# A change to a kernel

A Trainium2 kernel in raw Bass. Each change is traced through the code before it is run; then its result is given, and at the end why.

## The inputs

From the reference program:

~~~python
D_MODEL = 1024
BATCH = 1
SEQ = 256
DEPTH = 1
F32 = jnp.float32
EPS = 1e-6
PLE_DIM = 256
A_HEADS = 8
A_HEAD_DIM = 64
A_WIDTH = A_HEADS * A_HEAD_DIM
MOBA_BLOCK = 256
MOBA_TOPK = 3
MOBA_QCHUNK = 16
SSD_D_INNER = D_MODEL
SSD_HEAD_DIM = 64
SSD_HEADS = SSD_D_INNER // SSD_HEAD_DIM
SSD_GROUPS = 2
SSD_D_STATE = 128
SSD_CONV = 4
SSD_CHUNK = 256
SSD_CONV_DIM = SSD_D_INNER + 2 * SSD_GROUPS * SSD_D_STATE
MOE_GROUPS = 4
MOE_EXPERTS_PER_GROUP = 4
MOE_EXPERTS = MOE_GROUPS * MOE_EXPERTS_PER_GROUP
MOE_TOPK = 2
MOE_D_FF = 512
OFF_Q = 0
OFF_K = OFF_Q + A_WIDTH
OFF_V = OFF_K + A_WIDTH
OFF_Z = OFF_V + A_WIDTH
OFF_XBC = OFF_Z + SSD_D_INNER
OFF_DT = OFF_XBC + SSD_CONV_DIM
OFF_GA = OFF_DT + SSD_HEADS
OFF_GB = OFF_GA + D_MODEL
IN_DIM = OFF_GB + D_MODEL
HEAD_DIM = 64
QBLOCK = 128
EPS_2 = 1e-5
SWA_HEADS = 8
SWA_KV_HEADS = 2
SWA_WINDOW = 128
DIFF_HEADS = 4
NSA_HEADS = 8
NSA_KV_HEADS = 2
CMP_BLOCK = 32
CMP_STRIDE = 16
CMP_HIDDEN = 256
SEL_BLOCK = 64
SEL_TOPN = 16
def setup_inputs(seed=0):
    out = dict(first_inputs(seed))
    for name, value in second_inputs(seed + 1).items():
        if name != "x":
            out[name + "_2"] = value
    return out
def setup_inputs(seed=0):
    import zlib
    import numpy as np
    out = dict(_drawn_inputs(seed))
    spreads = {}
    factors = {'d_skip': 3.87,
     'ssd_norm_g': 2.725,
     'b_rg': 64.0,
     'b_re': 7.096,
     'b_in_2': 4.597,
     'sinks_2': 6.363,
     'diff_lambda_2': 5.271,
     'diff_subln_g_2': 2.838,
     'cmp_pos_2': 8.0,
     'cmp_b1_2': 40.077,
     'cmp_b2_2': 31.769,
     'router_b_2': 5.079,
     'exp_b1_2': 8.0,
     'exp_b2_2': 8.0,
     'ffn_norm_g': 3.987}
    for name, (base, spread) in spreads.items():
        noise = np.random.default_rng([zlib.crc32(name.encode()), seed]).standard_normal(out[name].shape)
        drawn = base * np.exp(spread * noise) if base else spread * noise
        out[name] = jnp.asarray(drawn.astype(out[name].dtype))
    for name, factor in factors.items():
        out[name] = (out[name] * factor).astype(out[name].dtype)
    return out
~~~

## The kernel

This version passes the check below. Parts that the changes do not touch are left out, as marked.

~~~python
from contextlib import ExitStack
import numpy as np
P = 128
T = 256
NT = T // P
D = 1024
KD = D // P
RING = 6
PASS = 4
SLOT = 4096
BIG = 1e30
R_BIG = 12484
def layouts():
    w1 = dict(q=0, k=512, v=1024, z=1536, xbc=2560, dt=4096, ga=4112, gb=5136)
    w2 = dict(qa=0, kva=512, qb=768, kb=1280, vb=1792, qc=2304, kvc=2816, kvw=3328, gn=3584, gm=3608)
    return w1, w2
def build(nc, a):
# ... lines 18 to 21 left out
    U32 = mybir.dt.uint32
    ACT = mybir.ActivationFunctionType
    AX = mybir.AxisListType
    W1, W2 = layouts()
    NE1, NE2 = 16, 32
    ctx = ExitStack()
    with ctx:
        sems = {}
        def sem(name):
            if name not in sems:
                sems[name] = ctx.enter_context(nc.semaphore(name))
            return sems[name]
        def sb(name, cols, dt=F32, parts=P):
            return ctx.enter_context(nc.sbuf_tensor(name, [parts, cols], dt))[:, :]
        ring = sb("ring", RING * SLOT)
        X = sb("x_resid", NT * D).rearrange("p (t n) -> p t n", t=NT)
        XT = sb("x_T", KD * T).rearrange("p (k t) -> p k t", k=KD)
# ... lines 39 to 42 left out
        r_at = sb("r_at", 2048)
        PT = r_at.rearrange("p (b m q) -> p b m q", b=2, m=8)
        AT = r_at.rearrange("p (k t) -> p k t", k=KD)
        ident = sb("ident", P)
        DM = sb("dist_causal", 512).rearrange("p (t k) -> p t k", t=2)
# ... lines 48 to 55 left out
        iota = sb("iota", P)
        io32 = iota[:, 0:32]
        ones = sb("ones", 256)
# ... lines 59 to 61 left out
        eps = sb("eps", 2)
        dtb, alog, dsk = sb("dt_bias_b", 16), sb("a_log_b", 16), sb("d_skip_b", 16)
        rb1, rb2 = sb("router_bias1", 20), sb("router_bias2", 32)
        snk, nsnk = sb("sinks_b", 8), sb("neg_sinks_b", 8)
        lamv = sb("lambda_b", 256)
        sub_g = sb("subln_b", P)
# ... lines 68 to 74 stand in the diff
        wgn = r_wsm.rearrange("p (k n) -> p k n", k=KD)
        st = sb("stats", 84)
        rt_s = sb("route", 228)
        comb0 = sb("combine", NT * 33).rearrange("p (t e) -> p t e", t=NT)
        comb = comb0[:, :, 1:33]
        rank = sb("rank", NT * 33).rearrange("p (t e) -> p t e", t=NT)
        sizes = sb("sizes", 34, mybir.dt.int32)
        r_big = sb("r_big", R_BIG)
# ... lines 83 to 113 left out
        ACC = take(2048).rearrange("p (t n) -> p t n", t=2)
        b1q = r_big[:, 0:1024].rearrange("p (b n) -> p b n", b=2)
        HIDT = r_big[:, 1024:3072].rearrange("p (b n) -> p b n", b=2)
# ... lines 117 to 124 stand in the diff
        YS = r_at[:, 0:1024]
        XG = r_at[:, 1024:2048].rearrange("p (k s) -> p k s", k=KD)
# ... lines 127 to 161 left out
        slots_of = r_u[:, 1024:1536]
        pairs = ctx.enter_context(nc.psum_tensor("pairs", [P, 4096], F32))[:, :]
        ps = [pairs[:, 1024 * i:1024 * i + 1024] for i in range(4)]
# ... lines 165 to 220 left out
        n1_exp, n2_exp = NE1, 2 * NE2
# ... lines 222 to 224 left out
        steps = {}
        seq = []
        def step(name, *names):
            for nm in (name,) + names:
                steps[nm] = len(seq)
                seq.append(nm)
        step("vec", "xt0", "xt1", "q", "k", "md0", "v", "md1", "z0", "md2", "z1", "md3", "x0", "md6",
# ... lines 232 to 245 stand in the diff
                                 qc="qc", kvc="kc", kvs="vsl", kvw="vwn", cw0="c0", cw1="c0", w2o0="no0", w2o1="no1")
# ... lines 247 to 252 left out
        def done_value(name):
            n = steps[name] + 1
            return n if steps[name] < n_s1 else n + 3 * n1_exp
        base_pd2 = len(seq) + 3 * n1_exp
        PD = sem("products_done")
        pair_free = [sem("pair0_free"), sem("pair1_free")]
        gate_free, up_free = sem("gate_psum_free"), sem("up_psum_free")
        slot_loaded = [sem(f"slot{i}_loaded") for i in range(RING)]
        def pair(name):
            return ps[steps[name] % 2]
# ... lines 263 to 300 left out
        def fill_range(c, part):
            at = 4 * (c - n_att1 - 1) + 2 * part
# ... lines 303 to 311 left out
        nm_s = st[:, 0:8].rearrange("p (b h) -> p b h", b=2)
        rs_s = st[:, 8:16].rearrange("p (b h) -> p b h", b=2)
        es_s = st[:, 16:24].rearrange("p (b h) -> p b h", b=2)
# ... lines 315 to 325 stand in the diff
        H4 = P // 4
        def size_of(eng, e):
            return eng.value_load(sizes[0:1, bass.ds(e + 1, 1)], min_val=0, max_val=3)
# ... lines 329 to 334 left out
        def in_turn(eng, size, body, widths=(32, 64, 128, 256)):
# ... lines 336 to 471 left out
        def _(pool):
            cnt = [0]
            def link(ins):
                cnt[0] += 1
                ins.then_inc(sem("pool_step"), 1)
                pool.wait_ge(sem("pool_step"), cnt[0])
# ... lines 478 to 497 left out
            link(g.iota(iota, pattern=[[1, P]], base=0, channel_multiplier=0, allow_small_or_imprecise_dtypes=True))
# ... lines 499 to 506 stand in the diff
            cnt = {}
            def link(ins, name="act_step"):
                cnt[name] = cnt.get(name, 0) + 1
                ins.then_inc(sem(name), 1)
                act.wait_ge(sem(name), cnt[name])
            def products(name):
                act.wait_ge(PD, done_value(name))
            def freed(ins, name):
                ins.then_inc(pair_free[steps[name] % 2], 1)
                act.wait_ge(pair_free[steps[name] % 2], steps[name] // 2 + 1)
            def square_sums(src, dst, nseg, width, scr):
                for t in range(NT):
                    for g in range(nseg):
                        link(s.activation(scr, src[:, t, g * width:(g + 1) * width], ACT.Square,
                                          accum_out=dst[:, t * nseg + g:t * nseg + g + 1]))
            def rms(src, eps_col, name, nseg=1, width=D, scr=None):
                square_sums(src, ss_s, nseg, width, scr)
                link(s.activation(ss_s[:, 0:NT * nseg], ss_s[:, 0:NT * nseg], ACT.Sqrt, bias=eps[:, eps_col:eps_col + 1],
                                  scale=1.0 / width), name)
# ... lines 526 to 530 left out
            def attention(c0, c1):
                for c in range(c0, c1):
# ... lines 533 to 538 left out
                    for h in range(4):
                        ins = s.activation(SC[:, b, h, 0:nk], SC[:, b, h, 0:nk], ACT.Exp, bias=nm_s[:, b, h:h + 1],
                                           accum_out=rs_s[:, b, h:h + 1])
# ... lines 542 to 545 left out
                    rows = 15 if kind == "cmp" else P
                    if c >= 2:
# ... lines 548 to 554 stand in the diff
            link(s.copy(VT, ps[0][:, 0:P]))
# ... lines 556 to 581 left out
            for g, (name, dst) in enumerate(gates):
                act.wait_ge(sem("decay_biased"), g + 1)
                s.activation(Mt[:, g % 2], Mt[:, g % 2], ACT.Exp).then_inc(sem("decay_exp"), 1)
# ... lines 585 to 588 left out
            for t in range(2):
                products(f"mt{t}")
# ... lines 591 to 605 stand in the diff
                    n = min(w, P)
                    act.wait_ge(sem(f"gathered{b}"), e + 1)
                    s.copy(XG[:, :, 0:n], got[:, :, 0:n]).then_inc(sem(f"xg_ready{b}"), 1)
                return body
            def turned(b, half, e, w):
                act.wait_ge(sem(f"hidden_turned{b}"), b * e + (half + 1))
                s.copy(HIDT[:, half, 0:4 * w], ps[2 - b][:, 0:4 * w]).then_inc(sem(f"hiddenT_ready{b}"), 1)
# ... lines 613 to 619 left out
            def outputs_and_picks(b, e, w, pd_down):
                n = 512 if b == 1 and w == H2 else 1024
                if b == 1 or w != T:
                    act.wait_ge(PD, pd_down)
# ... lines 624 to 628 left out
            with looped(act, 0, n1_exp) as e:
                size, size_next = size_of(act, e), size_of(act, e + 1)
                def body(w):
                    act.wait_ge(PD, 3 * e + (n_s1 + 1))
# ... lines 633 to 643 left out
            for h in range(2):
                products(f"pg{h}")
# ... lines 646 to 651 stand in the diff
            rms(X, 1, "rms_ready", scr=XN[:, 0])
            products("qa")
            freed(s.mul(qa, pair("qa"), 0.125), "qa")
            for nm, dst in (("ka", ka), ("ksl", ksl), ("kwn", kwn)):
# ... lines 656 to 679 left out
                if nm == "kwn":
                    products("vwn")
# ... lines 682 to 687 stand in the diff
            products("cT")
            for j in range(2):
                for m in range(2):
                    ins = s.activation(hid[:, j, m], pair("cT")[:, 512 * j + 30 * m:512 * j + 30 * m + 30],
                                       ACT.Gelu_apprx_tanh, bias=VT[:, 124 + 2 * j + m:125 + 2 * j + m])
                    if j and m:
# ... lines 694 to 699 stand in the diff
            attention(n_att1, len(chunks))
# ... lines 701 to 708 left out
                s.activation(gates2[b, h], gates2[b, h], ACT.Sigmoid).then_inc(sem("gates_ready"), 1)
# ... lines 710 to 715 stand in the diff
            act.wait_ge(sem("resid2_ready"), 1)
# ... lines 717 to 731 stand in the diff
                def body(w):
                    rows, n = (H2, 512) if w == H4 else (P, 512) if w == H2 else (P, 1024)
# ... lines 734 to 740 left out
                    rows_of(2, e + 1)(P)
# ... lines 742 to 747 stand in the diff
        def _(dve):
            v = nc.vector
            cnt = {}
            def link(ins, name="dve_step"):
                cnt[name] = cnt.get(name, 0) + 1
                ins.then_inc(sem(name), 1)
                dve.wait_ge(sem(name), cnt[name])
            def flag(name):
                cnt[name] = cnt.get(name, 0) + 1
                dve.sem_inc(sem(name), 1)
            def products(name):
                dve.wait_ge(PD, done_value(name))
            def freed(ins, name):
                ins.then_inc(pair_free[steps[name] % 2], 1)
                dve.wait_ge(pair_free[steps[name] % 2], steps[name] // 2 + 1)
# ... lines 763 to 765 left out
                dve.wait_ge(sem("rms_ready"), n_rms[0])
# ... lines 767 to 965 left out
            for h in range(2):
                products(f"a{h}")
                dve.wait_ge(pair_free[steps[f"ga{h}"] % 2], steps[f"ga{h}"] // 2 + 1)
# ... lines 969 to 976 left out
            for h in range(2):
                products(f"b{h}")
                dve.wait_ge(pair_free[steps[f"gb{h}"] % 2], steps[f"gb{h}"] // 2 + 1)
                freed(v.tensor_tensor(out=gateB[h], in0=two(f"b{h}"), in1=gateB[h], op=ALU.mult), f"b{h}")
                link(v.tensor_tensor(out=halves(MRG1, h), in0=halves(MRG1, h), in1=gateB[h], op=ALU.add), "merged")
                if h == 0:
# ... lines 983 to 988 stand in the diff
            flag("resid_ready")
# ... lines 990 to 1063 stand in the diff
                    for h in range(2):
                        ins = v.scalar_tensor_tensor(out=dst[:, t, 512 * h:512 * h + 512],
                                                     in0=ps[2 + t][:, 512 * h:512 * h + 512],
# ... lines 1067 to 1074 stand in the diff
                    e = 2 * i + k
                    dve.wait_ge(PD, 3 * e + (n_s1 + 1))
                    picks(1, e + 1, 1 - k)
                    dve.wait_ge(PD, 3 * e + (n_s1 + 2))
# ... lines 1079 to 1085 left out
                    dve.sem_inc(sem("sg_free"), 1)
# ... lines 1087 to 1089 left out
            dve.wait_ge(sem("outputs_added1"), n1_exp + 1)
# ... lines 1091 to 1139 left out
            def merge2(b, h):
# ... lines 1141 to 1146 left out
                else:
                    if b == 1:
                        dve.wait_ge(sem("gates_ready"), h + 3)
                    else:
                        dve.wait_ge(pair_free[steps[f"g2{h}"] % 2], steps[f"g2{h}"] // 2 + 1)
# ... lines 1152 to 1167 left out
            branch_rows(1)
# ... lines 1169 to 1216 stand in the diff
                if w == T:
# ... lines 1218 to 1223 left out
                else:
                    rows, n = (H2, 512) if w == H4 else (P, 512) if w == H2 else (P, 1024)
# ... lines 1226 to 1270 left out
        def _(pe):
            mm = nc.tensor.matmul
            def begin(name):
                m = steps[name]
                if m >= 2:
                    pe.wait_ge(pair_free[m % 2], m // 2)
                return ps[m % 2]
# ... lines 1278 to 1283 left out
            def all_free(name):
                for q in range(2):
                    pe.wait_ge(pair_free[q], (steps[name] - q) // 2 + 1)
# ... lines 1287 to 1297 left out
            def lin_N(name, w, xT, n, nk=KD, c0=0, bias=None):
                out = begin(name).rearrange("p (t n) -> p t n", t=NT)
                for t in range(NT):
                    for k in range(nk):
                        ins = mm(out[:, t, 0:n], xT[:, k, P * t:P * t + P], w[:, k, c0:c0 + n], start=(k == 0),
                                 stop=(k == nk - 1 and bias is None))
                    if bias is not None:
                        r, bc = bias
                        ins = mm(out[:, t, 0:n], ones[r:r + 1, 0:P], brow[r:r + 1, bc:bc + n], start=False, stop=True)
                ins.then_inc(PD, 1)
# ... lines 1308 to 1459 left out
            pe.wait_ge(pair_free[steps["yt0"] % 2], steps["yt0"] // 2 + 1)
            pe.wait_ge(pair_free[steps["yt1"] % 2], steps["yt1"] // 2 + 1)
# ... lines 1462 to 1469 left out
            for h in range(2):
                pe.wait_ge(pair_free[steps[f"mt{h}"] % 2], steps[f"mt{h}"] // 2 + 1)
            for h in range(2):
                lin_N(f"wo{h}", slot(I[f"wo{h}"], KD), AT1, 512)
            pe.wait_ge(sem("h2n_ready"), 1)
# ... lines 1475 to 1495 stand in the diff
                pe.wait_ge(slot_loaded[j % RING], load_value)
                w_ = ring[:, (j % RING) * SLOT:(j % RING + 1) * SLOT].rearrange("p (t n) -> p t n", t=KD)
                def body(w):
# ... lines 1499 to 1509 left out
                    ins.then_inc(PD, 1)
# ... lines 1511 to 1545 left out
            def up_of_all(e, buf):
                pe.wait_ge(sem("pickT_ready2"), e + 1)
# ... lines 1548 to 1559 left out
                ins.then_inc(PD, 4)
            def up_slot(j, n, i, size, e, buf):
                pe.wait_ge(slot_loaded[(j + n) % RING], value_of(j + n, i, 6))
                w_ = ring[:, ((j + n) % RING) * SLOT:((j + n) % RING + 1) * SLOT].rearrange("p (t n) -> p t n", t=2)
                def body(w):
                    if w == T:
                        up_of_all(e, buf)
                    else:
# ... lines 1568 to 1585 stand in the diff
                        ins.then_inc(PD, 1)
                    if w == T:
# ... lines 1588 to 1592 left out
                        pe.wait_ge(sem("xg_ready2"), e + 2)
# ... lines 1594 to 1604 left out
            def down_of_all():
# ... lines 1606 to 1611 left out
                pe.drain().then_inc(PD, 2)
            def down_slot(j, half, i, size):
                pe.wait_ge(slot_loaded[(j + half) % RING], value_of(j + half, i, 6))
                w_ = ring[:, ((j + half) % RING) * SLOT:((j + half) % RING + 1) * SLOT].rearrange("p (t n) -> p t n", t=4)
                def body(w):
                    if w == T:
                        down_of_all()
# ... lines 1619 to 1630 stand in the diff
                            per = w // H4
                            x = f // per
                            at = 2 * w * f + w * half
# ... lines 1634 to 1636 left out
                    ins.then_inc(PD, 1)
# ... lines 1638 to 1645 left out
            def gather2(e, buf):
                pe.wait_ge(sem("picked2"), e + 1)
                for k in range(KD):
                    for t in range(NT):
                        ins = mm(ps[1][:, P * k:P * k + P], HT[:, t, P * k:P * k + P], pick[:, buf, t],
                                 start=(t == 0), stop=(t == NT - 1))
                ins.then_inc(sem("gathered2"), 1)
# ... lines 1653 to 1668 left out
                pe.wait_ge(sem("pickT_ready2"), e + 1)
# ... lines 1670 to 1695 left out
                pe.wait_ge(sem("pickT_ready1"), e + 1)
# ... lines 1697 to 1708 left out
                pe.wait_ge(sem("xg_ready2"), e + 1)
# ... lines 1710 to 1720 left out
                pe.wait_ge(sem("xg_ready2"), e + 2)
                turn_picks2(buf)
            def experts1(j0, n):
# ... lines 1724 to 1726 left out
                    expert1(i, par, j0 + 3 * par, e, size_of(pe, e), size_of(pe, e - 1))
# ... lines 1728 to 1734 stand in the diff
                        expert2(i, par, j0 + 6 * par, e, size_of(pe, e))
# ... lines 1736 to 1743 left out
            for nm in ("p0", "p1", "ptr"):
                pe.wait_ge(pair_free[steps[nm] % 2], steps[nm] // 2 + 1)
# ... lines 1746 to 1833 left out
            for h in range(2):
                pe.wait_ge(pair_free[steps[f"nt{h + 2}"] % 2], steps[f"nt{h + 2}"] // 2 + 1)
            for h in range(2):
                lin_N(f"no{h}", slot(J[f"w2o{h}"], KD), AT, 512)
            pe.wait_ge(sem("h3n_ready"), 1)
# ... lines 1839 to 1861 stand in the diff
           "w_out_b", "w_out", "ffn_norm_g", "w_rg", "b_rg", "w_re", "b_re", "w_gate", "w_up", "w_down", "w_ple_proj",
# ... lines 1863 to 1880 left out
~~~

## The check

Each version is built for the chip and then run in the instruction-level simulator with its race detector on. The run must end, and the outputs must be finite and agree with the reference within bounds. A version can fail by a data race, a semaphore race, a deadlock, NaN or inf, wrong values, a read of memory that it has not written, or a refusal by the build. The simulator fills memory that was never written with NaN and refuses most reads of bytes that still belong to an earlier tile.

## Change 1, to the kernel above

~~~diff
--- before.py
+++ after.py
@@ -68,7 +68,8 @@
         cb2 = sb("cmp_b2_b", 64)
         cb2T = sb("cmp_b2_T", 1)
         cw2 = sb("cmp_w2", 4 * 64).rearrange("p (j k n) -> p j k n", j=2, k=2)
-        wr1 = sb("router_w1", KD * 20).rearrange("p (k n) -> p k n", k=KD)
+        r_wr1 = sb("router_w1", KD * 20 + 12)
+        wr1 = r_wr1[:, 0:KD * 20].rearrange("p (k n) -> p k n", k=KD)
         wr2 = sb("router_w2", KD * 32).rearrange("p (k n) -> p k n", k=KD)
         r_wsm = sb("w_small", KD * 24)
         wdt = r_wsm[:, 0:KD * 16].rearrange("p (k n) -> p k n", k=KD)
@@ -117,8 +118,7 @@
         HIDF = HID.rearrange("p b n -> p (b n)")
         HTF = HIDT.rearrange("p b n -> p (b n)")
         GSG = r_big[:, 7168:9216]
-        b2R = r_big[:, 1024:2048]
-        combT = r_big[:, 2048:2304]
+        lgT = r_big[:, 2048:2304]
         pick = r_big[:, 3072:3584].rearrange("p (b t s) -> p b t s", b=2, t=NT)
         tri = r_big[:, 3072:3584].rearrange("p (t k) -> p t k", t=NT)
         pickT = r_big[:, 3584:3840]
@@ -232,14 +232,14 @@
              "x1", "md7", "x2", "dt")
         step("G", "xsT0", "xsT1", "xsT2", "xsT3", "cs", "ot1", "cb0", "ga0", "cb1", "ga1", "cb2", "gb0", "cb3", "gb1")
         step("a0", "a1", "yt0", "yt1", "b0", "md8", "md9", "b1")
-        step("mt0", "mt1", "wo0", "wo1", "ht0", "ht1", "rt1", "hb0", "hb1", "rk1")
+        step("mt0", "mt1", "wo0", "wo1", "ht0", "ht1", "rp1", "hb0", "rt1", "hb1", "rk1")
         n_s1 = len(seq)
         step("p0", "p1", "ptr", "pg0", "pp0", "pg1", "pp1")
         step("md10", "md11", "md4", "md5")
         step("nt0", "nt1", "qa", "ka", "va", "qb", "kb", "vb", "qc", "kc", "ksl", "vsl", "kwn", "vwn", "gn")
         step("c0", "cT", "cc")
         step("bt0", "g20", "bt2", "y00", "y01", "g21", "bt1", "y20", "y21", "y10", "y11")
-        step("nt2", "nt3", "no0", "no1", "h20", "h21", "rt2", "hb2", "hb3", "rk2", "ct", "cb")
+        step("nt2", "nt3", "no0", "no1", "h20", "h21", "rp2", "hb2", "rt2", "hb3", "rk2", "ct")
         last_step_of_item = dict(q="q", k="k", v="v", z0="z0", z1="z1", x0="x0", x1="x1", x2="x2", woa="a1", ga0="ga0",
                                  ga1="ga1", wob0="b0", gb0="gb0", wob1="b1", gb1="gb1", wo0="wo0", wo1="wo1",
                                  pg0="pg0", pg1="pg1", pp="pp1", qa="qa", kva="va", qb="qb", kb="kb", vb="vb",
@@ -315,11 +315,20 @@
         rv_s = st[:, 24:28]
         lam_s = st[:, 28:36]
         ss_s = st[:, 36:52]
-        g8 = st[:, 52:60]
-        m8 = st[:, 60:68]
-        i8 = sb("top_index", 8, U32)
-        f8 = st[:, 68:76]
-        w8 = st[:, 76:84]
+        m16 = st[:, 52:68].rearrange("p (t n) -> p t n", t=NT)
+        i16 = sb("top_index", 16, U32).rearrange("p (t n) -> p t n", t=NT)
+        stackI = sb("stacked_ident", 32)
+        spare = sb("act_spare", 1)
+        f16 = st[:, 68:84].rearrange("p (t n) -> p t n", t=NT)
+        sel = rt_s[:, 0:64].rearrange("p (t e) -> p t e", t=NT)
+        sel_off = rt_s[:, 64:128].rearrange("p (t e) -> p t e", t=NT)
+        lg1 = rt_s[:, 128:168].rearrange("p (t n) -> p t n", t=NT)
+        grp = rt_s[:, 168:184].rearrange("p (t n) -> p t n", t=NT)
+        exps1 = rt_s[:, 184:194].rearrange("p (t n) -> p t n", t=NT)
+        in_grp = rt_s[:, 194:202].rearrange("p (t n) -> p t n", t=NT)
+        wts1 = rt_s[:, 202:208].rearrange("p (n t) -> p n t", t=NT)
+        lg2 = rt_s[:, 128:192].rearrange("p (t n) -> p t n", t=NT)
+        sum2 = rt_s[:, 192:194]
         n_vec, n_small, n_p = 11, 19, 20
         block = ctx.enter_context(nc.Block())
         H2 = P // 2
@@ -499,8 +508,11 @@
             link(g.memset(ones, 1.0))
             link(g.memset(eps[:, 0:1], 1e-6))
             link(g.memset(eps[:, 1:2], 1e-5))
-            link(g.memset(g8, -BIG))
+            link(g.memset(r_wr1[:, KD * 20:KD * 20 + 12], 0.0))
             g.memset(xbcP[:, :, 0:3], 0.0).then_inc(sem("constants_ready"), 1)
+            for name in ("mt1", "no1"):
+                pool.wait_ge(PD, done_value(name))
+                g.memset(YS, 0.0).then_inc(sem("ys_cleared"), 1)
         @block.scalar
         def _(act):
             s = nc.scalar
@@ -548,7 +560,10 @@
                         act.wait_ge(sem("outputs_done"), c - 1)
                     s.copy(PT[0:rows, b, 0:4 * nt], ps[2][0:rows, 0:512 * nt]).then_inc(sem("probsT_ready"), 1)
                     fill_copied(c, 1)
+            def table(func):
+                link(s.activation(spare, eps[:, 0:1], func))
             act.wait_ge(sem("constants_ready"), 1)
+            table(ACT.Sqrt)
             act.wait_ge(sem("x_loaded"), 16)
             rms(X, 0, "rms_ready", scr=XN[:, 0])
             products("vec")
@@ -591,15 +606,15 @@
                 freed(s.copy(AT1[:, 4 * t:4 * t + 4], pair(f"mt{t}")), f"mt{t}")
             act.wait_ge(sem("resid_ready"), 1)
             act.wait_ge(PD, done_value("wo1"))
-            rms(X, 0, "rms_ready", scr=AT.rearrange("p k t -> p (k t)")[:, 0:1024])
+            rms(X, 0, "rms_ready", scr=r_at[:, 1024:2048])
+            table(ACT.Exp)
             def rows_back(names):
                 for t in range(NT):
                     products(names[t])
                     freed(s.copy(HT[:, t], pair(names[t])), names[t])
             rows_back(("hb0", "hb1"))
             act.wait_ge(sem("route_exp"), 1)
-            for t in range(NT):
-                link(s.activation(rt_s[:, 64 * t:64 * t + 5], rt_s[:, 64 * t:64 * t + 5], ACT.Exp), "route_exped")
+            link(s.activation(exps1, exps1, ACT.Exp), "route_exped")
             def rows_of(b, e):
                 got = ps[b - 1].rearrange("p (k s) -> p k s", k=KD)
                 def body(w):
@@ -646,6 +661,7 @@
                 if h:
                     act.wait_ge(sem("ple_added"), 1)
                 freed(s.activation(sg, pair(f"pg{h}"), ACT.Sigmoid), f"pg{h}")
+            table(ACT.Sqrt)
             act.wait_ge(sem("ple_added"), 2)
             rms(X, 0, "rms_ready", scr=XN[:, 0])
             act.wait_ge(sem("x2_ready"), 1)
@@ -682,6 +698,7 @@
                     freed(s.copy(vwn, pair("vwn").rearrange("p (t n) -> p t n", t=2)[:, :, 0:128]), "vwn")
             products("gn")
             freed(s.activation(gts, pair("gn").rearrange("p (t n) -> p t n", t=2)[:, :, 0:24], ACT.Sigmoid), "gn")
+            table(ACT.Gelu_apprx_tanh)
             products("c0")
             link(s.copy(hrow[0:30], pair("c0")[0:30, 0:256]))
             freed(s.copy(hrow[32:62], pair("c0")[32:62, 0:256]), "c0")
@@ -694,6 +711,7 @@
                         freed(ins, "cT")
                     else:
                         link(ins)
+            table(ACT.Exp)
             products("cc")
             act.wait_ge(sem("lambda_sums"), 1)
             link(s.activation(lam_s[:, 0:2], lam_s[:, 0:2], ACT.Exp), "lambda_exp")
@@ -710,6 +728,7 @@
             products("g21")
             act.wait_ge(sem("merged2"), 1)
             freed(s.activation(gates2[2, 1], pair("g21"), ACT.Sigmoid), "g21")
+            table(ACT.Sqrt)
             for t in range(2):
                 products(f"nt{t + 2}")
                 freed(s.copy(AT[:, 4 * t:4 * t + 4], pair(f"nt{t + 2}")), f"nt{t + 2}")
@@ -717,15 +736,15 @@
             b1e = a["exp_b1_2"][0].rearrange("e (q n) -> (e q) n", q=4)
             for par in range(2):
                 act.dma_start(b1q[0:97:32, par], b1e[4 * par:4 * par + 4, :]).then_inc(sem(f"b1_loaded{par}"), 16)
-            act.dma_start(b2R[0:32, :], a["exp_b2_2"][0]).then_inc(sem("b2_loaded"), 16)
+            act.wait_ge(sem("ys_cleared"), 2)
+            act.dma_start(YS[0:32, :], a["exp_b2_2"][0]).then_inc(sem("b2_loaded"), 16)
             act.dma_start(growF, a["final_g_2"].rearrange("(o n) -> o n", o=1).broadcast_to([P, D]))\
                 .then_inc(sem("last_gain_loaded"), 16)
-            rms(X, 1, "rms_ready", scr=AT.rearrange("p k t -> p (k t)")[:, 0:1024])
+            rms(X, 1, "rms_ready", scr=r_at[:, 1024:2048])
+            table(ACT.Exp)
             rows_back(("hb2", "hb3"))
-            for t in range(2):
-                act.wait_ge(sem("route2_exp"), t + 1)
-                link(s.activation(w8[:, 4 * t:4 * t + 4], w8[:, 4 * t:4 * t + 4], ACT.Exp,
-                                  accum_out=rt_s[:, 224 + t:225 + t]), "route2_exped")
+            act.wait_ge(sem("route2_exp"), 1)
+            link(s.activation(lg2, lg2, ACT.Exp), "route2_exped")
             rows_of(2, 0)(P)
             with looped(act, 0, NE2) as e:
                 size = size_of(act, e)
@@ -742,6 +761,7 @@
                     hidden_T2(e, w)
                     outputs_and_picks(2, e, w, 6 * e + (base_pd2 + 6))
                 smallest_first(act, size, body)
+            table(ACT.Sqrt)
             act.wait_ge(sem("moe2_added"), 1)
             rms(X, 1, "rms_ready", scr=XN[:, 0])
         @block.vector
@@ -983,6 +1003,18 @@
                     mod_added(6)
                     mod_added(7)
                     mod_scale(24, 24)
+            def routing_ahead(n, before_all):
+                link(v.memset(rank[:, :, 32:33], -1.0))
+                link(v.memset(rank[:, :, n:n + 1], -1.0))
+                link(v.memset(comb0[:, :, 0:1], before_all))
+                link(v.memset(sizes[0:1, :], 0))
+                link(v.memset(pickT, 0.0))
+                link(v.tensor_scalar(tri, DM, 0.5 * BIG, None, ALU.is_lt))
+            link(v.memset(grp, -BIG))
+            link(v.tensor_tensor(out=stackI, in0=ident[:, 0:32], in1=ident[:, 32:64], op=ALU.add))
+            for q in range(2, 4):
+                link(v.tensor_tensor(out=stackI, in0=stackI, in1=ident[:, 32 * q:32 * q + 32], op=ALU.add))
+            routing_ahead(n1_exp, 0.0)
             for h in range(2):
                 products(f"wo{h}")
                 freed(v.tensor_tensor(out=halves(X, h), in0=two(f"wo{h}"), in1=halves(X, h), op=ALU.add), f"wo{h}")
@@ -990,74 +1022,80 @@
             scale_rows(XN, src=X)
             flag("h2n_ready")
             scaled_T(("ht0", "ht1"), VT[:, 8:16], None, "h2_ready")
-            def route_parts(t):
-                o = 64 * t
-                return rt_s[:, o:o + 8], rt_s[:, o + 12:o + 16], rt_s[:, o + 16:o + 32], rt_s[:, o + 32:o + 36]
-            products("rt1")
-            lg = rt_s[:, 128:168].rearrange("p (t n) -> p t n", t=2)
-            freed(v.tensor_tensor(out=lg, in0=pair("rt1").rearrange("p (t n) -> p t n", t=2)[:, :, 0:20],
-                                  in1=rb1.unsqueeze(1).broadcast_to([P, 2, 20]), op=ALU.add), "rt1")
-            for t in range(2):
-                e_, oh, ev, w_ = route_parts(t)
-                link(v.tensor_copy(g8[:, 0:4], lg[:, t, 0:4]))
-                link(v.max(out=m8, in_=g8))
-                link(v.max_index(out=i8, in_max=m8, in_values=g8))
-                link(v.tensor_copy(f8, i8))
-                link(v.tensor_scalar(oh, io32[:, 0:4], f8[:, 0:1], None, ALU.is_equal))
-                link(v.tensor_scalar(e_[:, 0:4], lg[:, t, 0:4], m8[:, 0:1], None, ALU.subtract))
-                link(v.tensor_scalar(oh, oh, -1.0, BIG, ALU.add, ALU.mult))
-                link(v.tensor_tensor(out=ev.rearrange("p (g e) -> p g e", g=4),
-                                     in0=lg[:, t, 4:20].rearrange("p (g e) -> p g e", g=4),
-                                     in1=oh.unsqueeze(2).broadcast_to([P, 4, 4]), op=ALU.add))
-                link(v.max(out=m8, in_=ev))
-                link(v.max_index(out=i8, in_max=m8, in_values=ev))
-                link(v.tensor_copy(f8, i8))
-                link(v.tensor_tensor(out=e_[:, 4:5], in0=m8[:, 1:2], in1=m8[:, 0:1], op=ALU.subtract))
-                link(v.tensor_copy(w_[:, 0:2], f8[:, 0:2]))
-            flag("route_exp")
-            dve.wait_ge(sem("route_exped"), 2)
-            for t in range(2):
-                e_, oh, ev, w_ = route_parts(t)
-                link(v.tensor_reduce(out=w_[:, 2:3], in_=e_[:, 0:4], axis=AX.X, op=ALU.add))
-                link(v.tensor_scalar(w_[:, 3:4], e_[:, 4:5], 1.0, None, ALU.add))
-                link(v.tensor_tensor(out=w_[:, 2:3], in0=w_[:, 2:3], in1=w_[:, 3:4], op=ALU.mult))
-                link(v.reciprocal(w_[:, 2:3], w_[:, 2:3]))
-                link(v.tensor_tensor(out=w_[:, 3:4], in0=w_[:, 2:3], in1=e_[:, 4:5], op=ALU.mult))
-                link(v.tensor_scalar(comb[:, t, 0:16], io32[:, 0:16], w_[:, 0:1], w_[:, 2:3], ALU.is_equal, ALU.mult))
-                link(v.tensor_scalar(ev, io32[:, 0:16], w_[:, 1:2], w_[:, 3:4], ALU.is_equal, ALU.mult))
-                link(v.tensor_tensor(out=comb[:, t, 0:16], in0=comb[:, t, 0:16], in1=ev, op=ALU.add))
+            def over(x, shape):
+                return x.broadcast_to(shape)
+            def logit_rows(part, name):
+                products(part)
+                freed(v.tensor_copy(lgT, pair(part)[:, 0:256]), part)
+                flag("logits_turned")
+                products(name)
+            def top(values, count):
+                for t in range(NT):
+                    link(v.max(out=m16[:, t], in_=values[:, t]))
+                    link(v.max_index(out=i16[:, t], in_max=m16[:, t], in_values=values[:, t]))
+                link(v.tensor_copy(f16[:, :, 0:count], i16[:, :, 0:count]))
+            def chosen(dst, n, q):
+                return v.tensor_tensor(out=dst, in0=over(io32[:, 0:n].unsqueeze(1), [P, NT, n]),
+                                       in1=over(f16[:, :, q:q + 1], [P, NT, n]), op=ALU.is_equal)
             def ranks(n, step_name):
-                sel = rt_s[:, 0:64].rearrange("p (t e) -> p t e", t=NT)
-                link(v.tensor_scalar(sel[:, :, 0:n], comb[:, :, 0:n], 0.0, None, ALU.is_gt))
-                link(v.tensor_scalar(tri, DM, 0.5 * BIG, None, ALU.is_lt), "tri_ready")
+                link(v.tensor_scalar(sel_off[:, :, 0:n], sel[:, :, 0:n], 2.0 * T, -(2.0 * T + 1.0), ALU.mult, ALU.add))
                 products(step_name)
                 cum = pair(step_name)[:, 0:2 * n].rearrange("p (t e) -> p t e", t=NT)
-                link(v.memset(rank[:, :, 32:33], -1.0))
-                link(v.memset(rank[:, :, n:n + 1], -1.0))
-                link(v.memset(comb0[:, :, 0:1], 0.0))
-                big = rt_s[0:1, 64:64 + n]
-                size = rt_s[0:1, 96:96 + n]
-                link(v.tensor_scalar(big, cum[0:1, 0], float(P), None, ALU.is_gt))
-                link(v.tensor_scalar(size, cum[0:1, 0], float(P // 2), None, ALU.is_gt))
-                link(v.memset(sizes[0:1, :], 0))
+                some = rt_s[0:1, 194:194 + n] if n == NE2 else rt_s[0:1, 210:210 + n]
                 if n == NE2:
-                    some = rt_s[0:1, 128:128 + n]
                     link(v.tensor_scalar(some, cum[0:1, 0], float(P // 4), None, ALU.is_gt))
-                    link(v.tensor_tensor(out=big, in0=big, in1=some, op=ALU.add))
-                link(v.tensor_tensor(out=sizes[0:1, 1:n + 1], in0=big, in1=size, op=ALU.add))
-                link(v.tensor_tensor(out=rank[:, :, 0:n], in0=cum, in1=sel[:, :, 0:n], op=ALU.mult))
-                freed(v.tensor_scalar(rank[:, :, 0:n], rank[:, :, 0:n], -1.0, None, ALU.add), step_name)
+                    link(v.scalar_tensor_tensor(out=some, in0=cum[0:1, 0], scalar=float(P // 2), in1=some,
+                                                op0=ALU.is_gt, op1=ALU.add))
+                else:
+                    link(v.tensor_scalar(some, cum[0:1, 0], float(P // 2), None, ALU.is_gt))
+                link(v.scalar_tensor_tensor(out=sizes[0:1, 1:n + 1], in0=cum[0:1, 0], scalar=float(P), in1=some,
+                                            op0=ALU.is_gt, op1=ALU.add))
+                freed(v.tensor_tensor(out=rank[:, :, 0:n], in0=cum, in1=sel_off[:, :, 0:n], op=ALU.add), step_name)
+            logit_rows("rp1", "rt1")
+            freed(v.tensor_tensor(out=lg1, in0=pair("rt1")[:, 0:40].rearrange("p (t n) -> p t n", t=NT),
+                                  in1=over(rb1.unsqueeze(1), [P, NT, 20]), op=ALU.add), "rt1")
+            link(v.tensor_copy(grp[:, :, 0:4], lg1[:, :, 0:4]))
+            top(grp, 1)
+            link(v.tensor_tensor(out=exps1[:, :, 0:4], in0=lg1[:, :, 0:4], in1=over(m16[:, :, 0:1], [P, NT, 4]),
+                                 op=ALU.subtract))
+            link(chosen(in_grp, 4, 0))
+            link(v.tensor_scalar(in_grp, in_grp, -1.0, BIG, ALU.add, ALU.mult))
+            ev = sel_off[:, :, 0:16]
+            for t in range(NT):
+                ins = v.tensor_tensor(out=ev[:, t].rearrange("p (g e) -> p g e", g=4),
+                                      in0=lg1[:, t, 4:20].rearrange("p (g e) -> p g e", g=4),
+                                      in1=over(in_grp[:, t].unsqueeze(2), [P, 4, 4]), op=ALU.add)
+            link(ins)
+            top(ev, 2)
+            one = [sel_off[:, :, 16:32], sel[:, :, 16:32]]
+            for q in range(2):
+                link(chosen(one[q], 16, q))
+            link(v.tensor_tensor(out=sel[:, :, 0:16], in0=one[0], in1=one[1], op=ALU.add), "sel_ready")
+            link(v.tensor_tensor(out=exps1[:, :, 4:5], in0=m16[:, :, 1:2], in1=m16[:, :, 0:1], op=ALU.subtract))
+            flag("route_exp")
+            ranks(n1_exp, "rk1")
+            def weights1():
+                dve.wait_ge(sem("route_exped"), 1)
+                w0, w1, total = wts1[:, 0], wts1[:, 1], wts1[:, 2]
+                link(v.tensor_reduce(out=total, in_=exps1[:, :, 0:4], axis=AX.X, op=ALU.add))
+                link(v.tensor_scalar(w1, exps1[:, :, 4], 1.0, None, ALU.add))
+                link(v.tensor_tensor(out=total, in0=total, in1=w1, op=ALU.mult))
+                link(v.reciprocal(w0, total))
+                link(v.tensor_tensor(out=w1, in0=w0, in1=exps1[:, :, 4], op=ALU.mult))
+                for q, w in enumerate((w0, w1)):
+                    link(v.tensor_tensor(out=one[q], in0=one[q], in1=over(w.unsqueeze(2), [P, NT, 16]), op=ALU.mult))
+                link(v.tensor_tensor(out=comb[:, :, 0:16], in0=one[0], in1=one[1], op=ALU.add))
             def picks(b, e, buf):
                 slots = iota if b == 1 else slots_of[:, bass.ds(size_of(dve, e) * P, P)]
                 for t in range(NT):
                     ins = v.tensor_scalar(pick[:, buf, t], slots, rank[:, t, bass.ds(e, 1)], None, ALU.is_equal)
                 ins.then_inc(sem(f"picked{b}"), 1)
             def start_experts(b):
-                link(v.memset(YS, 0.0))
-                link(v.memset(pickT, 0.0))
+                picks(b, 0, 0)
+                dve.wait_ge(sem("ys_cleared"), b)
+                if b == 2:
+                    dve.wait_ge(sem("b2_loaded"), 16)
                 dve.sem_inc(sem(f"ys_ready{b}"), 1)
-                dve.sem_inc(sem(f"pickT_ready{b}"), 1)
-                picks(b, 0, 0)
             def add_outputs(b, e, dst):
                 dve.wait_ge(sem(f"scattered{b}"), e + 1)
                 for t in range(NT):
@@ -1067,8 +1105,9 @@
                                                      scalar=comb0[:, t, bass.ds(e, 1)],
                                                      in1=dst[:, t, 512 * h:512 * h + 512], op0=ALU.mult, op1=ALU.add)
                 ins.then_inc(sem(f"outputs_added{b}"), 1)
-            ranks(n1_exp, "rk1")
             start_experts(1)
+            weights1()
+            dve.sem_inc(sem("pickT_ready1"), 1)
             dve.sem_inc(sem("sg_free"), 1)
             with looped(dve, 0, n1_exp // 2) as i:
                 for k in range(2):
@@ -1169,48 +1208,41 @@
             for b in (2, 1):
                 for h in range(2):
                     merge2(b, h)
+            routing_ahead(NE2, 1.0)
+            link(v.memset(ACC, 0.0))
+            for c, w in enumerate((H4, H2)):
+                link(v.tensor_copy(slots_of[:, P * c:P * c + P].rearrange("p (q s) -> p q s", s=w),
+                                   iota[:, 0:w].unsqueeze(1).broadcast_to([P, P // w, w])))
+            link(v.tensor_copy(slots_of[:, 2 * P:4 * P].rearrange("p (q s) -> p q s", s=P),
+                               iota.unsqueeze(1).broadcast_to([P, 2, P])))
             for h in range(2):
                 products(f"no{h}")
                 g1 = G12[:, 0, 512 * h:512 * h + 512].unsqueeze(1).broadcast_to([P, 2, 512])
                 freed(v.tensor_tensor(out=halves(MRG, h), in0=two(f"no{h}"), in1=g1, op=ALU.mult), f"no{h}")
                 link(v.tensor_tensor(out=halves(X, h), in0=halves(X, h), in1=halves(MRG, h), op=ALU.add))
             flag("resid2_ready")
-            for c, w in enumerate((H4, H2)):
-                link(v.tensor_copy(slots_of[:, P * c:P * c + P].rearrange("p (q s) -> p q s", s=w),
-                                   iota[:, 0:w].unsqueeze(1).broadcast_to([P, P // w, w])))
-            link(v.tensor_copy(slots_of[:, 2 * P:4 * P].rearrange("p (q s) -> p q s", s=P),
-                               iota.unsqueeze(1).broadcast_to([P, 2, P])))
             scale_rows(XN, src=X)
             flag("h3n_ready")
             scaled_T(("h20", "h21"), modT[:, 24:32], modT[:, 16:24], "h3_ready")
-            products("rt2")
-            lg2 = rt_s[:, 128:192].rearrange("p (t n) -> p t n", t=2)
-            freed(v.tensor_tensor(out=lg2, in0=pair("rt2").rearrange("p (t n) -> p t n", t=2)[:, :, 0:32],
-                                  in1=rb2.unsqueeze(1).broadcast_to([P, 2, 32]), op=ALU.add), "rt2")
-            for t in range(2):
-                link(v.max(out=m8, in_=lg2[:, t]))
-                link(v.max_index(out=i8, in_max=m8, in_values=lg2[:, t]))
-                link(v.tensor_copy(f8, i8))
-                link(v.tensor_scalar(w8[:, 4 * t:4 * t + 4], m8[:, 0:4], m8[:, 0:1], None, ALU.subtract), "route2_exp")
-                dve.wait_ge(sem("route2_exped"), t + 1)
-                link(v.reciprocal(rt_s[:, 224 + t:225 + t], rt_s[:, 224 + t:225 + t]))
-                link(v.tensor_scalar(w8[:, 4 * t:4 * t + 4], w8[:, 4 * t:4 * t + 4], rt_s[:, 224 + t:225 + t], None, ALU.mult))
-                for q in range(4):
-                    dst = comb[:, t, :] if q == 0 else rt_s[:, 192:224]
-                    link(v.tensor_scalar(dst, io32, f8[:, q:q + 1], w8[:, 4 * t + q:4 * t + q + 1], ALU.is_equal,
-                                         ALU.mult))
-                    if q:
-                        link(v.tensor_tensor(out=comb[:, t, :], in0=comb[:, t, :], in1=dst, op=ALU.add))
+            logit_rows("rp2", "rt2")
+            freed(v.tensor_tensor(out=lg2, in0=pair("rt2")[:, 0:64].rearrange("p (t n) -> p t n", t=NT),
+                                  in1=over(rb2.unsqueeze(1), [P, NT, 32]), op=ALU.add), "rt2")
+            top(lg2, 4)
+            link(chosen(sel, 32, 0))
+            for q in range(1, 4):
+                link(chosen(sel_off, 32, q))
+                link(v.tensor_tensor(out=sel, in0=sel, in1=sel_off, op=ALU.add), "sel_ready" if q == 3 else "dve_step")
+            link(v.tensor_tensor(out=lg2, in0=lg2, in1=over(m16[:, :, 0:1], [P, NT, 32]), op=ALU.subtract), "route2_exp")
             ranks(NE2, "rk2")
+            start_experts(2)
+            dve.wait_ge(sem("route2_exped"), 1)
+            link(v.tensor_tensor(out=lg2, in0=lg2, in1=sel, op=ALU.mult))
+            link(v.tensor_reduce(out=sum2, in_=lg2, axis=AX.X, op=ALU.add))
+            link(v.reciprocal(sum2, sum2))
+            link(v.tensor_tensor(out=comb, in0=lg2, in1=over(sum2.unsqueeze(2), [P, NT, 32]), op=ALU.mult), "combine_ready")
             products("ct")
-            freed(v.tensor_copy(combT[0:32, :], pair("ct")[0:32, 0:256]), "ct")
-            products("cb")
-            for t in range(2):
-                link(v.tensor_copy(ACC[:, t], ps[2 + t]))
-            flag("acc_ready")
-            dve.wait_ge(PD, done_value("cb"))
-            dve.sem_inc(pair_free[steps["cb"] % 2], 1)
-            start_experts(2)
+            freed(v.tensor_copy(pickT[0:32, :], pair("ct")[0:32, 0:256]), "ct")
+            dve.sem_inc(sem("pickT_ready2"), 1)
             dve.sem_inc(sem("outputs_added2"), 1)
             def hidden2(e, w):
                 dve.wait_ge(PD, 6 * e + (base_pd2 + 4))
@@ -1475,21 +1507,33 @@
             transposes("ht0", XN, 0)
             transposes("ht1", XN, 4)
             pe.wait_ge(sem("h2_ready"), 1)
-            lin_N("rt1", wr1, XT, 20)
-            def rows_back(names):
+            def logits(part, rows):
+                o = begin(part)
+                for k in range(KD):
+                    q = 32 * (k % 4)
+                    ins = mm(o[q:q + 32, 0:256], rows[k], XT[:, k], start=(k < 4), stop=(k >= 4))
+                ins.then_inc(PD, 1)
+            def logits_back(name, turn, n):
+                o = begin(name)
+                pe.wait_ge(sem("logits_turned"), turn)
                 for t in range(NT):
-                    o = begin(names[t])
-                    for k in range(KD):
-                        ins = nc.tensor.transpose(o[:, P * k:P * k + P], XT[:, k, P * t:P * t + P], ident)
-                    ins.then_inc(PD, 1)
+                    ins = mm(o[:, n * t:n * t + n], lgT[:, P * t:P * t + P], stackI[:, 0:n], start=True, stop=True)
+                ins.then_inc(PD, 1)
+            def rows_back(name, t):
+                o = begin(name)
+                for k in range(KD):
+                    ins = nc.tensor.transpose(o[:, P * k:P * k + P], XT[:, k, P * t:P * t + P], ident)
+                ins.then_inc(PD, 1)
             def ranks(n, step_name, turn):
-                pe.wait_ge(sem("tri_ready"), turn)
-                sel = rt_s[:, 0:64].rearrange("p (t e) -> p t e", t=NT)
+                pe.wait_ge(sem("sel_ready"), turn)
                 o = begin(step_name)
                 mm(o[:, 0:n], tri[:, 0, 0:P], sel[:, 0, 0:n], start=True, stop=False)
                 mm(o[:, 0:n], tri[:, 1, 0:P], sel[:, 1, 0:n], start=False, stop=True)
                 mm(o[:, n:2 * n], tri[:, 1, P:T], sel[:, 1, 0:n], start=True, stop=True).then_inc(PD, 1)
-            rows_back(("hb0", "hb1"))
+            logits("rp1", [r_wr1[:, 20 * k:20 * k + 32] for k in range(KD)])
+            rows_back("hb0", 0)
+            logits_back("rt1", 1, 20)
+            rows_back("hb1", 1)
             ranks(n1_exp, "rk1", 1)
             all_free("rk1")
             def half_up(j, load_value, dst, size):
@@ -1568,18 +1612,25 @@
                         if w == P and n == 0:
                             pe.wait_ge(sem("pickT_ready2"), e + 1)
                         if w == P and n:
-                            with nc.Fori(0, 4, engines=[pe.engine]) as q:
+                            last = n == 3
+                            with nc.Fori(0, 3 if last else 4, engines=[pe.engine]) as q:
                                 for k in range(2 * n, 2 * n + 2):
                                     mm(pairs[:, bass.ds(q * 512, 512)], XG[:, k],
                                        ring[:, bass.ds(q * 512 + (j + n) % RING * SLOT + 2048 * (k % 2), 512)],
-                                       start=(k == 0), stop=False)
-                            if n < 3:
-                                ins = pe.drain()
+                                       start=False, stop=(k == KD - 1))
+                            if last:
+                                for k in range(2 * n, 2 * n + 2):
+                                    ins = mm(pairs[:, 1536:2048], XG[:, k], w_[:, k % 2, 1536:2048], start=False,
+                                             stop=(k == KD - 1))
+                            else:
+                                for q in range(2 * n - 2, 2 * n):
+                                    ins = mm(pairs[:, 512 * q:512 * q + 512], ones[32 * q:32 * q + 1, 0:P],
+                                             b1q[32 * q:32 * q + 1, buf], start=False, stop=False)
                         else:
                             for k in range(2 * n, 2 * n + 2):
                                 for out, stat, q, rows in up_parts(w):
                                     ins = mm(out, stat(k), w_[:, k % 2, 512 * q:512 * q + 512], start=(k == 0), stop=False)
-                        if n == 3:
+                        if n == 3 and w != P:
                             for out, stat, q, rows in up_parts(w):
                                 ins = mm(out, ones[32 * q:32 * q + 1, 0:rows], b1q[32 * q:32 * q + 1, buf], start=False,
                                          stop=True)
@@ -1619,12 +1670,16 @@
                         return
                     if w == P:
                         with nc.Fori(0, 2, engines=[pe.engine]) as o_:
-                            for f in range(4):
+                            for f in range(3):
                                 at = P * (4 * half + f)
                                 mm(pairs[:, bass.ds(o_ * 512 + 2048, 512)], HTF[:, at:at + P],
                                    W2_all[:, bass.ds(o_ * 512 + D * (4 * half + f), 512)],
-                                   start=(half == 0 and f == 0), stop=(half == 1 and f == 3))
-                        pe.drain().then_inc(PD, 1)
+                                   start=(half == 0 and f == 0), stop=False)
+                        at = P * (4 * half + 3)
+                        for o_ in range(2):
+                            ins = mm(ps[2][:, 512 * o_:512 * o_ + 512], HTF[:, at:at + P],
+                                     w_[:, 3, 512 * o_:512 * o_ + 512], start=False, stop=(half == 1))
+                        ins.then_inc(PD, 1)
                         return
                     for o_ in range(2):
                         for f in range(4):
@@ -1728,7 +1783,6 @@
                 pe.wait_ge(sem("pickT_ready1"), n + 1)
                 scatter1(n, size_of(pe, n - 1))
             def experts2(j0, n):
-                gather2(0, 0)
                 with looped(pe, 0, n // PASS) as i:
                     for par in range(PASS):
                         e = PASS * i + par
@@ -1839,23 +1893,19 @@
             transposes("h20", XN, 0)
             transposes("h21", XN, 4)
             pe.wait_ge(sem("h3_ready"), 1)
-            lin_N("rt2", wr2, XT, 32)
-            rows_back(("hb2", "hb3"))
+            logits("rp2", [wr2[:, k] for k in range(KD)])
+            rows_back("hb2", 0)
+            logits_back("rt2", 2, 32)
+            rows_back("hb3", 1)
             ranks(NE2, "rk2", 2)
+            pe.wait_ge(pair_free[steps["hb3"] % 2], steps["hb3"] // 2 + 1)
+            gather2(0, 0)
+            pe.wait_ge(sem("combine_ready"), 1)
             o = begin("ct")
             for t in range(2):
                 ins = nc.tensor.transpose(o[0:32, P * t:P * t + P], comb[:, t], ident)
             ins.then_inc(PD, 1)
-            pe.wait_ge(pair_free[steps["ct"] % 2], steps["ct"] // 2 + 1)
-            pe.wait_ge(sem("b2_loaded"), 16)
-            begin("cb")
-            for t in range(2):
-                for h in range(2):
-                    ins = mm(ps[2 + t][:, 512 * h:512 * h + 512], combT[0:32, P * t:P * t + P],
-                             b2R[0:32, 512 * h:512 * h + 512], start=True, stop=True)
-            ins.then_inc(PD, 1)
-            pe.wait_ge(sem("acc_ready"), 1)
-            all_free("cb")
+            all_free("ct")
             experts2(base_exp2, NE2)
 _OUT = (1, T, D)
 _INPUTS = ["x", "p", "mix_norm_g", "w_in", "conv_w", "conv_b", "dt_bias", "a_log", "d_skip", "ssd_norm_g", "w_out_a",
~~~

### Trace

1. Hunks in order.
 - `r_wr1` is padded to 172 columns. `combT` and `b2R` go, and `lgT` takes `r_big[:, 2048:2304]`.
 - Steps `rp1` and `rp2` are added and `cb` is removed, so positions and PSUM pairs move.
 - Stats and route views are renamed. `stackI` and `spare` are new.
 - Pool zeroes the pad, and zeroes `YS` twice (`ys_cleared`).
 - ACT gains `table(...)` calls, scratch moves to `r_at[:, 1024:2048]`, exps are merged, and the `exp_b2_2` DMA goes into `YS[0:32]`.
 - DVE gains `routing_ahead`, new routing and `weights1`. `start_experts` no longer clears, and `pickT` holds the combine weights.
 - PE gains `logits` and `logits_back`. `w == P` matmuls lose their drains, `gather2(0, 0)` moves ahead of `ct`, and `cb` goes.

2. Pad bounds. The last `r_wr1` slice for k=7 is columns 140 to 172, and the tensor has 160+12 = 172. Pool's memset writes columns 160:172 before `constants_ready`. `wr2[:, k]` is 32 wide. In bounds, and written.

3. Is `logits` legal accumulation? The output `o[q:q+32, 0:256]` sits in quadrant k%4. Trips k=0..3 start, one per quadrant, and k=4..7 accumulate with stop. The Trainium skill's PSUM page says the clear by a first matmul covers the bank on the written 32-partition quadrants only, so the four groups in one bank do not disturb each other. All four quadrants are written before `lgT` copies 128 partitions.

4. `logits_back` contracts 128 partitions of `lgT` with `stackI`. The latter is the sum of four identity slices, so entry (p, j) is 1 where p%32 = j, and this sums the four quadrants. The t=0 and t=1 groups are single matmuls on disjoint columns, so the second start clears bits but not data. `logits_turned` reaches 1, then 2, matching `turn`.

5. `YS` life. Pool waits PD for `mt1`, then for `no1`. The ACT scratch moved to the upper half of `r_at`, so it does not meet the clear. ACT waits `ys_cleared` at 2 before the DMA into `YS[0:32]`, and DVE waits `b2_loaded` at 16 before `ys_ready2`. Ordered by printed lines.

6. The bias by scatter: `comb0` column 0 is 1.0, `ACC` starts at 0, `pickT` rows 0:32 hold the transposed combine matrix, and its other rows are zero from `routing_ahead`. Adding output e=-1 then gives combine times bias rows. The scatter body is left out. Whether `tri`, `ACC` or `slots_of` alias buffers still live at their earlier writes depends on left-out layout lines; no finding there.

7. Up projection at `w == P`: n=0 takes the else branch with start at k=0. n=1 adds biases q=0,1 and n=2 adds q=2,3. n=3 loops q=0..2 and does q=3 outside, with stop at k=7. Every q gets eight products and one bias. Down: f=0..2 in the loop, f=3 outside, stop at half 1. The PD increment rides on the last matmul, and matmuls complete in order.

8. Which pairs do the new steps use? Parity has to be counted, because `pair(name)` and `begin` use `steps[name] % 2`, while `gather2` is hard-wired to `ps[1]`. `vec`..`md6` are 0..13 and `x1`..`dt` are 14..17. `G`..`gb1` are 18..32 and `a0`..`b1` are 33..40. `mt0` 41, `mt1` 42, `wo0` 43, `wo1` 44, `ht0` 45, `ht1` 46, `rp1` 47, `hb0` 48, `rt1` 49, `hb1` 50, `rk1` 51, so n_s1 = 52. `p0`..`pp1` are 52..58, `md10`..`md5` 59..62, `nt0`..`gn` 63..77, `c0`..`cc` 78..80, `bt0`..`y11` 81..91. Then `nt2` 92, `nt3` 93, `no0` 94, `no1` 95, `h20` 96, `h21` 97, `rp2` 98, `hb2` 99, `rt2` 100, `hb3` 101, `rk2` 102, `ct` 103. Thus `hb3` is on `ps[1]`, `rk2` on `ps[0]` and `ct` on `ps[1]`.

9. Is `ps[1]` free when `gather2(0, 0)` writes it? PE waits `pair_free[101 % 2]` for 101//2+1 = 51, which is ACT's release of `hb3`, after its copy into `HT`. `gather2` also waits `picked2`. The write is safe. It fills all of `ps[1]`, pairs columns 1024 to 2048, banks 2 and 3, and increments `gathered2`.

10. Who reads that result? ACT, by `rows_of(2, 0)(P)`: `got = ps[b - 1]` is `ps[1]`. It waits `gathered2` for 1, copies `got[:, :, 0:128]` into `XG`, and increments `xg_ready2`.

11. What does PE do next? It waits `combine_ready`, then `begin("ct")` waits `pair_free[1]` for 103//2 = 51. That value was already reached by `hb3`; neither `gather2` nor the ACT copy has a step or increments `pair_free`. PE then transposes into `ps[1][0:32, 0:256]`, which is bank 2, quadrant 0.

12. Does `combine_ready` imply that ACT's copy has finished? DVE's chain is `start_experts(2)` (which raises `picked2`), wait `route2_exped` for 1, multiply, reduce, reciprocal, multiply, `combine_ready`. On ACT, the exp that raises `route2_exped` stands before `rows_of(2, 0)(P)`: `link(s.activation(lg2, lg2, ACT.Exp), "route2_exped")` precedes the copy. So DVE's chain depends on the exp only, and runs beside gather and copy. Nothing in it follows `xg_ready2`. The printed `gather2` lines end in `ins.then_inc(sem("gathered2"), 1)`, and no printed wait on `xg_ready2` lies between it and `ct`.

13. Could the old order have closed it? Before, `gather2(0, 0)` was the first line of `experts2`, behind `all_free("cb")`, so every rotating step was over. The move removes that separation. The new `all_free("ct")` comes after the transpose and covers only DVE's release of `ct`.

14. Consequence: PE's write to `ps[1][0:32, 0:256]` and ACT's read of all `ps[1]` are unordered. If the write lands first, XG gets combine weights in place of gathered values for expert 0. If they overlap, it is also a bank and quadrant conflict, which the PSUM page says the chip raises as an error. On either schedule the pair of accesses is unordered, so a race detector can report it regardless of values.

15. Other places, briefly. `rk1` is followed by `all_free`, so stage 1 has no twin of this. DVE's `rk2` reads `ps[0]` and finishes before `picks`. `ct`'s DVE copy reads `ps[1]` after PD. No deadlock appears: `ct` needs only `combine_ready`, and ACT's exp does not wait on `ct`.

16. Weighing: the unordered access to `ps[1]` between PE's `ct` transpose and ACT's copy of the first gathered rows is a printed fault, and it exists on every schedule. Wrong values would come only on some of them. The forecast is a data race in the second routing stage. The remaining doubt is the left-out lines after `gather2`'s last printed line.

Verdict before the run: it fails with a data race (chance of passing: 6 in 100).

### Result

The version failed with a data race.

~~~text
PsumBankConflict: PSUM bank conflict (core 0): Activation READ(pairs) and the earlier PE WRITE(pairs) both use PSUM bank 2, partitions 0-31, and nothing orders them: the earlier instruction is PE instruction #2758 and engine Activation is only synchronized with PE instructions through #2756.
Prior Instruction I-9366 :  PE Matmult out=[dt.float32@pairs_set+1152:[[4096, 32], [1, 128]]] in=[dt.float32@ident_set:[[128, 128], [1, 128]], dt.float32@combine_set+34:[[66, 128], [1, 32]]] start_tensor_calc=True stop_tensor_calc=True is_transpose=True tile_size=(128, 32) tile_position=(0, 0)  update:S[products_done]++1
Current Instruction I-1166 : ACT TensorCopy wait:S[gathered2]>=1 out=[dt.float32@r_at_set+1024:[[2048, 128], [1, 1024]]] in=[dt.float32@pairs_set+1024:[[4096, 128], [1, 1024]]]  update:S[xg_ready2]++1
~~~

## Trying a fix

Steps 9 to 14 found this. PE instruction #2758 is the `ct` transpose for t=1 at `pairs` column 1152. ACT's copy, which raises `xg_ready2`, reads from column 1024 and follows PE only through #2756. PE must wait for `xg_ready2` at 1 before writing `ct`.

~~~diff
--- before.py
+++ after.py
@@ -1902,4 +1902,5 @@
             gather2(0, 0)
             pe.wait_ge(sem("combine_ready"), 1)
+            pe.wait_ge(sem("xg_ready2"), 1)
             o = begin("ct")
             for t in range(2):
~~~

The first `xg_ready2` increment completes with ACT's copy out of `ps[1]`, so both transposes now follow that read. No cycle appears: the copy needs `gathered2`, raised earlier on PE, and the exp needs `route2_exp`, raised before `rk2`. The next increment needs a later gather, so it is ordered after this wait. The remaining risk is the rest of stage two, which the first message hid: the bias carried by the scatter, and the changed matmul loops. A pass is likely. Chance of passing: 83 in 100.

The patched version passed the check.

The pass confirms that the wait closes the conflict and leaves no other fault that this check finds; the patched version was not run on a chip. It cures the fault and keeps the change, giving up the overlap of the `ct` transposes with ACT's copy. "PE must wait" is too strong: some chain must order the `ct` transposes after the copy while `ct` stays in `ps[1]` behind the gather; a free bank outside 2 and 3, or `ct` finished before the gather, would also do. No printed line shows another place.

## Why change 1 failed

The rule comes from the Trainium skill's PSUM page: two engines that use one PSUM bank and 32-partition quadrant must be ordered, whichever bytes they touch. In the earlier kernel `gather2(0, 0)` stood first in `experts2`, behind `all_free("cb")`, so no rotating step came between the gather and ACT's copy. On a chip an overlap gives `PSUM_COLLISION` and wrong reads, and a transpose landing first replaces gathered values.

The trace in hindsight. Steps 8 to 12 decided it, and their recounted positions hold. Step 12 says too much in "depends on the exp only": `start_experts(2)` also waits for `ys_cleared` at 2 and `b2_loaded` at 16. Neither follows ACT's copy, so its finding stands.

Step 13 is false in "covers only DVE's release of `ct`": `all_free("ct")` also waits `pair_free[0]` at (103 - 0)//2 + 1 = 52, which is the release of `rk2`. It still comes too late to protect the copy.

Step 6 left aliasing open on left-out lines, and step 5 does not settle what else lay in `r_at`. The patched version's pass shows no fault there, but does not print those lines. The doubt about lines left out after `gather2` is settled: they hold no ordering for ACT's copy.

To carry over. When a step with a hard-wired PSUM pair is moved among steps that rotate pairs by count, work out which later rotating step is the first to take that pair. Then check that its waits cover the reader of the moved result, since `pair_free` does not count that reader.
